# A change to a kernel

A Trainium2 kernel in raw Bass. Each change is traced through the code before it is run; then its result is given, and at the end why.

## The inputs

From the reference program:

~~~python
D_MODEL = 1024
BATCH = 1
SEQ = 256
DEPTH = 2
CTX_LEN = 256
GRID_W = 64
GLA_HEADS = 4
GLA_DK = 64
GLA_DV = 128
GLA_KW = GLA_HEADS * GLA_DK
GLA_VW = GLA_HEADS * GLA_DV
DECAY_RANK = 16
GATE_NORMALIZER = 16.0
CHUNK = 64
CONV_CH = D_MODEL - GLA_VW
CONV_K = 3
MIX_W = GLA_VW + CONV_CH
PROJ_SIZES = (GLA_KW, GLA_KW, GLA_VW, GLA_VW, DECAY_RANK, DECAY_RANK, CONV_CH, CONV_CH, CONV_CH)
PROJ_W = sum(PROJ_SIZES)
D_FF = 2816
N_EXPERTS = 8
TOP_K = 2
D_FF_EXPERT = 3584
N_DENSE = (DEPTH + 1) // 2
N_MOE = DEPTH // 2
EPS = 1e-6
kernel_name = "hybrid_gla_shortconv_moe_dit"
_drawn_inputs = setup_inputs
def setup_inputs(seed: int = 0) -> dict:
    key = jax.random.key(seed)
    ks = iter(jax.random.split(key, 32))
    nrm = lambda shape, scale: jax.random.normal(next(ks), shape, jnp.float32) * scale
    gain = lambda shape: 1.0 + nrm(shape, 0.02)
    d = D_MODEL
    return {
        "x": nrm((BATCH, SEQ, d), 1.0),
        "c": nrm((BATCH, d), 1.0),
        "ctx": nrm((BATCH, CTX_LEN, d), 1.0),
        "c_ctx": nrm((d,), 1.0),
        "w_mod": nrm((DEPTH, d, 6 * d), d ** -0.5),
        "b_mod": nrm((DEPTH, 6 * d), 0.02),
        "g_mix_pre": gain((DEPTH, d)),
        "g_mix_post": gain((DEPTH, d)),
        "w_in": nrm((DEPTH, d, PROJ_W), d ** -0.5),
        "w_decay": nrm((DEPTH, 2, DECAY_RANK, GLA_KW), DECAY_RANK ** -0.5),
        "b_decay": nrm((DEPTH, 2, GLA_KW), 0.5),
        "gla_norm": gain((DEPTH, GLA_DV)),
        "conv_w": nrm((DEPTH, CONV_K, CONV_CH), CONV_K ** -0.5),
        "w_out": nrm((DEPTH, MIX_W, d), MIX_W ** -0.5),
        "g_ffn_pre": gain((DEPTH, d)),
        "g_ffn_post": gain((DEPTH, d)),
        "w1": nrm((N_DENSE, d, D_FF), d ** -0.5),
        "w3": nrm((N_DENSE, d, D_FF), d ** -0.5),
        "w2": nrm((N_DENSE, D_FF, d), D_FF ** -0.5),
        "w_router": nrm((N_MOE, d, N_EXPERTS), d ** -0.5),
        "e_w1": nrm((N_MOE, N_EXPERTS, d, D_FF_EXPERT), d ** -0.5),
        "e_w3": nrm((N_MOE, N_EXPERTS, d, D_FF_EXPERT), d ** -0.5),
        "e_w2": nrm((N_MOE, N_EXPERTS, D_FF_EXPERT, d), D_FF_EXPERT ** -0.5),
    }
def setup_inputs(seed=0):
    import zlib
    import numpy as np
    out = dict(_drawn_inputs(seed))
    spreads = {}
    factors = {'gla_norm': 4.047}
    for name, (base, spread) in spreads.items():
        noise = np.random.default_rng([zlib.crc32(name.encode()), seed]).standard_normal(out[name].shape)
        drawn = base * np.exp(spread * noise) if base else spread * noise
        out[name] = __import__('jax').numpy.asarray(drawn.astype(out[name].dtype))
    for name, factor in factors.items():
        out[name] = (out[name] * factor).astype(out[name].dtype)
    return out
~~~

## The kernel

This version passes the check below. Parts that the changes do not touch are left out, as marked.

~~~python
from contextlib import ExitStack
from itertools import islice
import numpy as np
import concourse.bass as bass
from concourse import mybir
F32 = mybir.dt.float32
BF16 = mybir.dt.bfloat16
F32R = mybir.dt.float32r
I32 = mybir.dt.int32
U8 = mybir.dt.uint8
ALU = mybir.AluOpType
ACT = mybir.ActivationFunctionType
LOG_AND_EXP = "natural_log_exp_and_others"
AX_X = mybir.AxisListType.X
P = 128
D = 1024
KD = D // P
CTX, SEQ = 256, 256
TOK = CTX + SEQ
TT = SEQ // P
DEPTH = 2
HEADS, DK, DV = 4, 64, 128
# ... lines 23 to 30 left out
JF = DFF // P
NE = 8
DFE = 3584
# ... lines 34 to 47 left out
RINGW = ROWS_AT + 1024
UNITS = 2 * JF
PAIRS = KD // 2
IN_UNITS = []
# ... lines 52 to 56 left out
IN_AT_UNIT = {unit: u for u, unit in enumerate(IN_UNITS)}
BLK = 512
NB = DFE // BLK
PIECES = 6
# ... lines 61 to 74 stand in the diff
    eng.br_cond(chosen < FEW + 1, f"{tag}_few0", f"{tag}_wide0")
    nc.switch_bb(f"{tag}_wide0", parent=root)
    eng.br_cond(chosen < P + 1, f"{tag}_mid0", f"{tag}_big0")
# ... lines 78 to 124 left out
    turn = [0]
# ... lines 126 to 153 left out
        blocks = range(4) if L == 0 else range(2, 4)
# ... lines 155 to 225 left out
def hybrid_backbone(nc, x, c, ctx_in, c_ctx, w_mod, b_mod, g_mix_pre, g_mix_post, w_in, w_decay, b_decay, gla_norm,
# ... lines 227 to 231 left out
    for n, (name, bank, chunks) in enumerate(uses):
# ... lines 233 to 242 left out
    for half in range(2):
# ... lines 244 to 254 left out
    with ExitStack() as stack:
        def sb(name, shape, dt=F32):
            return stack.enter_context(nc.sbuf_tensor(name, shape, dt))
        def sem(name):
            return stack.enter_context(nc.semaphore(name))
# ... lines 260 to 263 left out
        ring, ring_r = sb_twice("ring", [P, RINGW])
# ... lines 265 to 273 left out
        ident = sb("ident", [P, P])
# ... lines 275 to 290 left out
        ps = [stack.enter_context(nc.psum_tensor(f"ps{i}", [P, 512], F32)) for i in range(8)]
# ... lines 292 to 323 left out
        xsel = part(2048, KD, P)
        xsel_high = part(0, KD, P, of=work_r)
        xsel_low = part(1024, KD, P, of=work_r)
        xsel2 = part(JF * TOK + 1024, KD, P)
        yslot = part(5120, 2, D)
# ... lines 329 to 333 left out
        yacc = part(3072, TT, D)
        gate_diag, gate_rows = xT[:, :, 0:P], xT[:, :, P:2 * P]
        esg = part(10240, 2, BLK)
        slotno = part(13312, 256)
        before = part(13568, P)
        tie = part(13696, NE * NE)
        rank_words = part(13760, 2, TT, NE * NE)
# ... lines 341 to 346 stand in the diff
        highs = [x_low[:, 0:4, :].rearrange("p a b -> p (a b)"), x_low[:, 4:8, :].rearrange("p a b -> p (a b)"),
                 norms_r[:, 2:6, :].rearrange("p a b -> p (a b)")]
# ... lines 349 to 360 left out
        def slot(name, of=ring):
# ... lines 362 to 409 left out
        piece_in = [sem(f"piece_in{i}") for i in range(ESLOTS)]
        piece_free = [sem(f"piece_free{i}") for i in range(ESLOTS)]
        high_ready = sem("high_ready")
# ... lines 413 to 421 left out
        swt_ready = sem("swt_ready")
        swt_done = sem("swt_done")
# ... lines 424 to 429 stand in the diff
        eh_ready = sem("eh_ready")
        y_ready = sem("y_ready")
        y_vector = sem("y_vector")
# ... lines 433 to 450 left out
        for name, tiles in sums:
# ... lines 452 to 474 left out
        def unit_weights(u, of=ring):
# ... lines 476 to 480 left out
        def in_chunk(u):
            kind, L, i = IN_UNITS[u]
            return ("wo", L, i // 4) if kind == "y" else (kind, L)
        def in_words(u, of=ring):
            kind, L, i = IN_UNITS[u]
# ... lines 486 to 493 left out
        def wait_used(eng, u):
            kind, L, i = IN_UNITS[u]
            if IN_UNITS[u] in PAIR_UNITS:
                eng.wait_ge(pair_used, PAIR_UNITS.index(IN_UNITS[u]) + 1)
            elif kind == "qk":
                wait_tile(eng, ("k", L, RT - 1))
            elif kind == "v":
                wait_tile(eng, ("v", L, NG - 1))
            else:
                wait_tile(eng, (kind, L, i))
        def wait_step_used(eng, d):
            if d % JF == JF - 1:
# ... lines 506 to 537 stand in the diff
            return w[0, expert, r0:r0 + tiles * P, a:a + n].rearrange("e (k p) n -> p (e k) n", p=P)
        def count_of(eng, e):
            if e == 0:
                return eng.value_load(cnt_i[0:1, 0:1], min_val=0, max_val=SEQ)
            if e == 1:
                eng.wait_ge(order_ready, 1)
            return eng.value_load(queue_i[0:1, 0, e:e + 1], min_val=0, max_val=SEQ)
        @block.sync
        def _(sp):
            for t in range(NG):
                src = ctx_in[0] if t < 2 else x[0]
                sp.dma_start(xrow[:, t, :], src[(t % 2) * P:(t % 2 + 1) * P, :]).then_inc(rows_in, 16)
            for ch in chunk_order:
# ... lines 551 to 555 left out
                kind = ch[0]
                dst = slot(ch)
# ... lines 558 to 565 left out
                elif kind == "wo":
                    sp.dma_start(d3, rows(w_out[ch[1]], 512 * ch[2], 512)).then_inc(full, 16)
                elif kind == "ff":
                    d4 = dst.rearrange("p (w k n) -> p w k n", w=2, k=KD)
                    sp.dma_start(d4[:, 0], rows(w1[0], 256 * ch[1], 256)).then_inc(full, 16)
                    sp.dma_start(d4[:, 1], rows(w3[0], 256 * ch[1], 256)).then_inc(full, 16)
                else:
                    k0 = 8 * ch[2]
                    nk = min(8, JF - k0)
                    src = rows(w2[0][k0 * P:(k0 + nk) * P], 512 * ch[1], 512)
                    sp.dma_start(d3[:, 0:nk], src).then_inc(full, 16)
            for e in range(NE):
                expert = slice(0, 1)
# ... lines 579 to 602 stand in the diff
                             osb[:, i // 2, (i % 2) * 512:(i % 2 + 1) * 512]).then_inc(stored, 16)
            sp.wait_ge(stored, 64)
# ... lines 605 to 619 left out
        def _(pe):
# ... lines 621 to 978 left out
            def add_slots(e, y, w, tiles):
                for t, half in SUMS:
                    if t == 0:
                        pe.wait_ge(y_vector if half else y_scalar, STEPS * (e + 1))
                    elif half == 1 and e + 1 < NE:
                        pe.wait_ge(swt_done, e + 2)
                    for s in range(tiles):
                        ins = pe.matmul(ps[(2, 3, 6, 7)[2 * t + half]][:], w(s, half)[:, t * P:(t + 1) * P],
                                        y(s, half), start=(s == 0), stop=(s == tiles - 1))
# ... lines 988 to 1050 stand in the diff
                turn(NB - 1)
                down(NB - 2, (1,))
                down(NB - 1).then_inc(y_ready, STEPS)
            def few_end(e):
                H = FEW
                add_slots(e, lambda s, half: yslot[H * half:H * half + H, 0, 0:512],
# ... lines 1057 to 1066 stand in the diff
                            cols = slice(q * BLK, (q + 1) * BLK)
                            pe.matmul(outs[q], high[q], w_high_[:, cols], start=q < first, stop=False,
                                      skip_group_check=True)
                            ins = pe.matmul(outs[q], low[q], w_high_[:, cols], start=False, stop=False,
                                            skip_group_check=True)
                        if part_ is parts[-1]:
                            ins.then_inc(high_used, 1)
                        pe.wait_ge(low_ready, n + 1)
                        for q in part_:
                            ins = pe.matmul(outs[q], high[q], w_low_[:, q * BLK:(q + 1) * BLK], start=False,
# ... lines 1077 to 1100 stand in the diff
                    pe.wait_ge(eh_ready, e * STEPS + 2 * b + 2)
# ... lines 1102 to 1108 stand in the diff
                                            ((0, 2), (1, 3)) if b == NB - 1 and i == 1 else (range(4),))
                    return ins
# ... lines 1111 to 1126 stand in the diff
                    turn_weights(e + 1)
                down(NB - 1)
                add_slots(e, lambda s, half: yslot[:, 0, half * 512:(half + 1) * 512],
                          lambda s, half: swt[:, e % 2, :], 1)
            def big(e):
                pe.sem_inc(high_used, PER)
# ... lines 1133 to 1136 left out
                for half in range(2):
                    acc = ps[4 + half]
                    for j in range(4):
                        m = 4 * half + j
                        for t in range(TT):
                            ins = pe.matmul(acc[:, j * P:(j + 1) * P], htok[:, t, m * P:(m + 1) * P],
                                            selg[:, e % 2, t, P:2 * P], start=(t == 0), stop=(t == TT - 1))
                    ins.then_inc(extra_ready, 1)
                for t in range(TT):
# ... lines 1146 to 1190 stand in the diff
                pe.wait_ge(y_vector, STEPS * (e + 1))
                add_slots(e, lambda s, half: yslot[:, s, half * 512:(half + 1) * 512],
                          lambda s, half: swt2[:, :] if s else swt[:, e % 2, :], 2)
# ... lines 1194 to 1207 left out
        def _(act):
# ... lines 1209 to 1360 left out
                wait_tile(act, ("P", L, len(LEVELS), 3))
# ... lines 1362 to 1428 left out
            for i in range(2):
                wait_tile(act, ("gate", i))
                drains(act.copy(gate_rows[:, 4 * i:4 * i + 4, :],
# ... lines 1432 to 1434 left out
            for i in range(4):
                wait_tile(act, ("ht", i))
                drains(act.copy(htok[:, i // 2, (i % 2) * 512:(i % 2 + 1) * 512], bank(("ht", i))[:]), ("ht", i))
            act.wait_ge(route_ready, 1)
            def take_gather(e, to):
                act.wait_ge(gather_ready, 2 * e + 2)
                act.copy(to[:, 4:8, :], ps[5][:].rearrange("p (m t) -> p m t", m=4)).then_inc(xsel_scalar, 1)
            def few(e):
# ... lines 1443 to 1501 stand in the diff
                for n, (t, half) in enumerate(SUMS):
                    i = 2 * t + half
# ... lines 1504 to 1507 left out
                act.activation(token_sums[:, 4:6], token_sums[:, 4:6], ACT.Ln, scale=1.0 / D,
# ... lines 1509 to 1513 left out
        def _(dve):
# ... lines 1515 to 1553 left out
            def low_part(dst, src, high):
                return dve.tensor_tensor(dst, src, high, ALU.subtract)
# ... lines 1556 to 1717 left out
                        wait_tile(dve, ("P", L, s - 1, 3))
# ... lines 1719 to 1781 left out
                wait_tile(dve, ("P", L, len(LEVELS) - 1, 3))
# ... lines 1783 to 2005 left out
            def take_gather(e):
                dve.wait_ge(gather_ready, 2 * e + 1)
                src = ps[4][:].rearrange("p (m t) -> p m t", m=4)
# ... lines 2009 to 2021 left out
            def few(e):
                H = FEW
                dve.sem_inc(extra_done, 3)
                dve.sem_inc(low_ready, PER)
                dve.sem_inc(eh_low_ready, STEPS)
                dve.sem_inc(xsel_low_ready, 1)
                dve.wait_ge(swt_done, e + 1)
                dve.tensor_copy(swt_up[H:2 * H, :], swt[0:H, e % 2, :])
                for b in range(NB):
                    dve.wait_ge(esg_ready, e * STEPS + 2 * b + 2)
                    if b >= 2:
                        dve.wait_ge(turn_ready, e * STEPS + 2 * (b - 2) + 2)
# ... lines 2034 to 2040 stand in the diff
                    take_gather(e + 1)
                    take_weights(e + 1)
            def few_end(e):
                H = FEW
                dve.wait_ge(y_ready, STEPS * (e + 1))
                dve.tensor_copy(yslot[H:2 * H, 0, 0:512], ps[0][H:2 * H, :]).then_inc(y_vector, STEPS)
                add_slots(e)
            def mid(e):
# ... lines 2049 to 2064 stand in the diff
                    low_part(eh_low[:, b % 2, :], ps[6 + b % 2][:],
                             eh_high[:, b % 2, :].bitcast(F32)).then_inc(eh_low_ready, 2)
                for n in range(PER + 2):
                    if n == 2:
# ... lines 2069 to 2084 stand in the diff
                dve.wait_ge(y_ready, STEPS * (e + 1))
                dve.tensor_copy(yslot[:, 0, 512:1024], ps[1][:]).then_inc(y_vector, STEPS)
                add_slots(e)
            def big(e):
                dve.sem_inc(low_ready, PER)
                dve.sem_inc(eh_low_ready, STEPS)
                dve.sem_inc(xsel_low_ready, 1)
                for half in range(2):
                    dve.wait_ge(extra_ready, 3 * e + half + 1)
                    dve.tensor_copy(xsel2[:, 4 * half:4 * half + 4, :],
# ... lines 2095 to 2122 stand in the diff
                add_slots(e)
            select(0)
            arrange()
            take_gather(0)
            take_weights(0)
            def rest():
                def gate_row(i):
                    cols = slice((i % 2) * 512, (i % 2 + 1) * 512)
                    dve.wait_ge(sum_done, 4 * (NE - 1) + SUMS.index((i // 2, i % 2)) + 1)
                    dve.tensor_tensor(osb[:, i // 2, cols].rearrange("p (k n) -> p k n", k=4),
                                      yacc[:, i // 2, cols].rearrange("p (k n) -> p k n", k=4),
                                      gate_rows[:, 4 * (i % 2):4 * (i % 2) + 4, :], ALU.mult).then_inc(y_gated, 1)
# ... lines 2135 to 2142 left out
                for i in range(4):
                    cols = slice((i % 2) * 512, (i % 2 + 1) * 512)
# ... lines 2145 to 2166 left out
~~~

## The check

Each version is built for the chip and then run in the instruction-level simulator with its race detector on. The run must end, and the outputs must be finite and agree with the reference within bounds. A version can fail by a data race, a semaphore race, a deadlock, NaN or inf, wrong values, a read of memory that it has not written, or a refusal by the build. The simulator fills memory that was never written with NaN and refuses most reads of bytes that still belong to an earlier tile.

## Change 1, to the kernel above

~~~diff
--- before.py
+++ after.py
@@ -61,14 +61,26 @@
 PIECE = 4 * BLK
 ESLOTS = RINGW // PIECE
 FEW = 64
-GATE_UP = [(b, i) for b in range(NB) for i in range(4)]
-ORDER = sum([GATE_UP[4 * b:4 * b + 4] + [(b - 1, 4), (b - 1, 5)] * (b > 0) for b in range(NB)], [])
-ORDER += [(NB - 1, 4), (NB - 1, 5)]
+SPANS = [[b for b in (2 * s, 2 * s + 1) if b < NB] for s in range((NB + 1) // 2)]
+NS = len(SPANS)
+ROUNDS = [2 * KD // (4 // len(blocks)) for blocks in SPANS]
+def gate_up(s):
+    return [("gu", s, i) for i in range(ROUNDS[s])]
+def downs(s):
+    return [("dn", b, i) for b in SPANS[s] for i in range(2)]
+ORDER = sum([gate_up(s) + (downs(s - 1) if s else []) for s in range(NS)], []) + downs(NS - 1)
 PLACE = {piece: n for n, piece in enumerate(ORDER)}
 PER = len(ORDER)
 HIGHS = 3
 STEPS = 2 * NB
 SUMS = [(t, half) for half in range(2) for t in range(2)]
+def big_step(b, t):
+    blocks = SPANS[b // 2]
+    return 4 * (b // 2) + t * len(blocks) + b % 2
+gates_end = [("gu", s, ROUNDS[s] - 2) for s in range(NS)]
+ups_end = [("gu", s, ROUNDS[s] - 1) for s in range(NS)]
+turns_at = {("gu", s, ROUNDS[s] // 2 - 1): SPANS[s - 1] for s in range(1, NS)}
+turns_at["dn", NB - 3, 1] = SPANS[NS - 1]
 def lay_out(nc, eng, tag, count_of, few, few_end, mid, big, rest):
     root = nc.cur_bb
     chosen = count_of(eng, 0)
@@ -341,6 +353,8 @@
         spare_words = mixT[:, :, :].rearrange("p a b -> p (a b)")
         hid = spare_words[:, 0:2 * BLK].rearrange("p (a n) -> p a n", a=2)
         eh = spare_words[:, 2 * BLK:4 * BLK].rearrange("p (a n) -> p a n", a=2)
+        big_hid = spare_words[:, 0:4 * BLK].rearrange("p (a n) -> p a n", a=4)
+        big_eh = spare_words[:, 4 * BLK:8 * BLK].rearrange("p (a n) -> p a n", a=4)
         rounded_words = x_high[:, :, :].rearrange("p a b -> p (a b)")
         eh_high = rounded_words[:, 2 * BLK:4 * BLK].rearrange("p (a n) -> p a n", a=2)
         eh_low = rounded_words[:, 4 * BLK:6 * BLK].rearrange("p (a n) -> p a n", a=2)
@@ -424,6 +438,7 @@
         extra_ready = sem("extra_ready")
         extra_done = sem("extra_done")
         gu_ready = sem("gu_ready")
+        egate_ready = sem("egate_ready")
         esg_ready = sem("esg_ready")
         hid_ready = sem("hid_ready")
         turn_ready = sem("turn_ready")
@@ -506,32 +521,41 @@
                 wait_tile(eng, ("y2", 4 * (d // JF) + 3))
             else:
                 eng.wait_ge(w2_used, d - d // JF + 1)
-        def piece(e, b, i):
-            at_ = e * PER + PLACE[b, i]
+        def piece(e, key):
+            at_ = e * PER + PLACE[key]
             return at_ % ESLOTS, at_ // ESLOTS
-        def piece_words(e, b, i, of=ring):
-            s = piece(e, b, i)[0]
+        def piece_words(e, key, of=ring):
+            s = piece(e, key)[0]
             return of[:, s * PIECE:(s + 1) * PIECE]
-        def wait_piece(eng, e, b, i):
-            s, turn_ = piece(e, b, i)
+        def wait_piece(eng, e, key):
+            s, turn_ = piece(e, key)
             eng.wait_ge(piece_in[s], 16 * (turn_ + 1))
         free_count = [0] * ESLOTS
         freed_by = {}
         for e_ in range(NE):
-            for b_, i_ in ORDER:
-                s_ = piece(e_, b_, i_)[0]
-                if i_ == 3:
-                    freed_by[e_, b_, i_] = (gu_ready, e_ * STEPS + 2 * b_ + 2)
-                elif i_ == 5 and b_ == NB - 1:
-                    freed_by[e_, b_, i_] = (y_ready, STEPS * (e_ + 1))
+            for key_ in ORDER:
+                s_ = piece(e_, key_)[0]
+                kind_, n_, i_ = key_
+                if kind_ == "gu" and i_ == ROUNDS[n_] - 2:
+                    freed_by[e_, key_] = (egate_ready, e_ * STEPS + 2 * SPANS[n_][-1] + 2)
+                elif kind_ == "gu" and i_ == ROUNDS[n_] - 1:
+                    freed_by[e_, key_] = (gu_ready, e_ * STEPS + 2 * SPANS[n_][-1] + 2)
+                elif key_ == ("dn", NB - 1, 1):
+                    freed_by[e_, key_] = (y_ready, STEPS * (e_ + 1))
                 else:
                     free_count[s_] += 1
-                    freed_by[e_, b_, i_] = (piece_free[s_], free_count[s_])
-        def frees(ins, e, b, i):
-            if freed_by[e, b, i][0] is piece_free[piece(e, b, i)[0]]:
-                ins.then_inc(piece_free[piece(e, b, i)[0]], 1)
+                    freed_by[e_, key_] = (piece_free[s_], free_count[s_])
+        def frees(ins, e, key):
+            if freed_by[e, key][0] is piece_free[piece(e, key)[0]]:
+                ins.then_inc(piece_free[piece(e, key)[0]], 1)
         def wait_free(eng, at_):
-            eng.wait_ge(*freed_by[(at_ // PER, *ORDER[at_ % PER])])
+            eng.wait_ge(*freed_by[at_ // PER, ORDER[at_ % PER]])
+        def gate_bank(b):
+            return ps[2 + b % 2]
+        def up_bank(b):
+            return ps[3] if len(SPANS[b // 2]) == 1 else ps[6 + b] if b < 2 else ps[4 + b % 2]
+        def narrow_bank(b):
+            return ps[(4 if b // 2 == 1 else 2) + b % 2]
         def rows(w, a, n):
             return w[:, a:a + n].rearrange("(k p) n -> p k n", p=P)
         def expert_rows(w, expert, r0, tiles, a, n):
@@ -579,24 +603,26 @@
                 if e:
                     sp.wait_ge(order_ready, 1)
                     expert = bass.ds(sp.value_load(queue_i[0:1, 1, e:e + 1], min_val=0, max_val=NE - 1), 1)
-                for b, i in ORDER:
-                    s, turn_ = piece(e, b, i)
+                for key in ORDER:
+                    s, turn_ = piece(e, key)
                     if turn_ == 0 and s < 2 * SLOTS:
                         sp.wait_ge(tile_ready, chunk_last[last_chunk[s // 2]] + 1)
                     elif turn_ == 0:
                         wait_tile(sp, ("mcol", 1, 11) if s == ESLOTS - 1 else ("y", 1, KD - 1))
                     else:
-                        wait_free(sp, e * PER + PLACE[b, i] - ESLOTS)
-                    dst = piece_words(e, b, i)
-                    if i < 4:
-                        k0 = 4 * (i // 2)
+                        wait_free(sp, e * PER + PLACE[key] - ESLOTS)
+                    dst = piece_words(e, key)
+                    kind, n, i = key
+                    if kind == "gu":
+                        tiles = 4 // len(SPANS[n])
+                        width = PIECE // tiles
                         w = e_w3 if i % 2 else e_w1
-                        sp.dma_start(dst.rearrange("p (k n) -> p k n", k=4),
-                                     expert_rows(w, expert, k0 * P, 4, b * BLK, BLK)).then_inc(piece_in[s], 16)
+                        src = expert_rows(w, expert, (i // 2) * tiles * P, tiles, 2 * BLK * n, width)
+                        sp.dma_start(dst.rearrange("p (k n) -> p k n", k=tiles), src).then_inc(piece_in[s], 16)
                     else:
-                        r0 = b * BLK + (i - 4) * 2 * P
-                        sp.dma_start(dst.rearrange("p (k n) -> p k n", k=2),
-                                     expert_rows(e_w2, expert, r0, 2, 0, D)).then_inc(piece_in[s], 16)
+                        r0 = n * BLK + i * 2 * P
+                        src = e_w2[0, expert, r0:r0 + 2 * P, :].rearrange("e (p k) n -> p (e k n)", k=2)
+                        sp.dma_start(dst, src).then_inc(piece_in[s], 16)
             for i in range(4):
                 wait_drained(sp, ("out", i))
                 sp.dma_start(out[0, (i // 2) * P:(i // 2 + 1) * P, (i % 2) * 512:(i % 2 + 1) * 512],
@@ -988,63 +1014,75 @@
                     ins.then_inc(sum_ready, 1)
                 if e + 1 < NE:
                     gather(e + 1, 1)
+            def every_second(a, j):
+                return a.rearrange("p (i c q) -> p i q c", i=2, q=2)[:, j // 2, j % 2]
             def few(e):
                 H = FEW
                 x = xsel
                 pe.sem_inc(extra_ready, 3)
                 pe.sem_inc(high_used, PER)
-                def hidden(b, half):
-                    acc = ps[2 + b % 2]
-                    if half == 0 and b >= 2:
-                        pe.wait_ge(hid_ready, e * STEPS + 2 * (b - 2) + 2)
-                    for w in range(2):
-                        wait_piece(pe, e, b, 2 * half + w)
-                    for kk in range(4):
-                        k = 4 * half + kk
-                        for w in range(2):
-                            ins = pe.matmul(acc[H * w:H * w + H, :], x[:, k, 0:H],
-                                            piece_words(e, b, 2 * half + w)[:, kk * BLK:(kk + 1) * BLK],
-                                            start=(k == 0), stop=(k == KD - 1), skip_group_check=True)
-                            if kk == 3:
-                                frees(ins, e, b, 2 * half + w)
-                    if half == 1:
-                        ins.then_inc(gu_ready, 2)
+                def hidden(s, part_):
+                    blocks = SPANS[s]
+                    tiles = 4 // len(blocks)
+                    if part_ == 0 and s >= 2:
+                        pe.wait_ge(hid_ready, e * STEPS + 2 * (2 * s - 4 + len(blocks) - 1) + 2)
+                    half = ROUNDS[s] // 2
+                    for i in range(part_ * half, (part_ + 1) * half, 2):
+                        pair = [("gu", s, i + w) for w in range(2)]
+                        for key in pair:
+                            wait_piece(pe, e, key)
+                        for kk in range(tiles):
+                            k = (i // 2) * tiles + kk
+                            for n, b in enumerate(blocks):
+                                at_ = (kk * len(blocks) + n) * BLK
+                                for w in range(2):
+                                    ins = pe.matmul(narrow_bank(b)[H * w:H * w + H, :], x[:, k, 0:H],
+                                                    piece_words(e, pair[w])[:, at_:at_ + BLK],
+                                                    start=(k == 0), stop=(k == KD - 1), skip_group_check=True)
+                                    if kk == tiles - 1 and b == blocks[-1]:
+                                        frees(ins, e, pair[w])
+                                        if k == KD - 1:
+                                            ins.then_inc(gu_ready if w else egate_ready, 2 * len(blocks))
                 def turn(b):
                     pe.wait_ge(hid_ready, e * STEPS + 2 * b + 2)
                     if b >= 2:
                         pe.wait_ge(eh_ready, e * STEPS + 2 * (b - 2) + 2)
                     for q in range(2):
                         ins = pe.transpose(ps[6 + b % 2][:, q * P:(q + 1) * P],
-                                           hid[:, b % 2, q * P:(q + 1) * P], ident[:])
+                                           hid[:, b % 2, 0:2 * P].rearrange("p (c q) -> p q c", q=2)[:, q], ident[:])
                     ins.then_inc(turn_ready, 2)
                 def down(b, parts=(0, 1)):
                     pe.wait_ge(eh_ready, e * STEPS + 2 * b + 2)
                     for i in parts:
-                        wait_piece(pe, e, b, 4 + i)
+                        key = ("dn", b, i)
+                        wait_piece(pe, e, key)
                         for jj in range(2):
                             j = 2 * i + jj
                             for half in range(2):
                                 o = jj * D + half * BLK
                                 ins = pe.matmul(ps[0][H * half:H * half + H, :],
                                                 eh[:, b % 2, ((j % 2) * 2 + j // 2) * H:][:, 0:H],
-                                                piece_words(e, b, 4 + i)[:, o:o + BLK],
+                                                piece_words(e, key)[:, o:o + BLK],
                                                 start=(b == 0 and j == 0), stop=(b == NB - 1 and j == 3),
                                                 skip_group_check=True)
-                        frees(ins, e, b, 4 + i)
+                        frees(ins, e, key)
                     return ins
                 pe.wait_ge(xsel_vector, e + 1)
                 if e:
                     pe.wait_ge(sum_done, 4 * e)
-                for b in range(NB):
-                    hidden(b, 0)
-                    if b:
-                        turn(b - 1)
+                for s in range(NS):
+                    hidden(s, 0)
+                    if s:
+                        for b in SPANS[s - 1]:
+                            turn(b)
                     else:
                         pe.wait_ge(xsel_scalar, e + 1)
-                    hidden(b, 1)
-                    if b < NB - 1 and b:
-                        down(b - 1)
+                    hidden(s, 1)
+                    if s and s < NS - 1:
+                        for b in SPANS[s - 1]:
+                            down(b)
                 next_gather(e)
+                down(NB - 3)
                 down(NB - 2, (0,))
                 if e + 1 < NE:
                     turn_weights(e + 1)
@@ -1057,10 +1095,10 @@
                           lambda s, half: swt_up[H:2 * H, :] if half else swt[0:H, e % 2, :], 1)
             def mid(e):
                 pe.sem_inc(extra_ready, 3)
-                def piece_product(b, i, outs, high, low, first, last, parts=(range(4),)):
-                    n = e * PER + PLACE[b, i]
+                def piece_product(key, outs, high, low, first, last, parts=(range(4),)):
+                    n = e * PER + PLACE[key]
                     w_high_ = highs[n % HIGHS]
-                    w_low_ = piece_words(e, b, i, ring_r)
+                    w_low_ = piece_words(e, key, ring_r)
                     for part_ in parts:
                         pe.wait_ge(high_ready, n + 1)
                         for q in part_:
@@ -1077,24 +1115,31 @@
                                             stop=q >= 4 - last, skip_group_check=True)
                         if len(parts) > 1:
                             ins.then_inc(y_ready, STEPS // 2)
-                    frees(ins, e, b, i)
+                    frees(ins, e, key)
                     return ins
-                def hidden(b, half):
-                    if half == 0 and b >= 2:
-                        pe.wait_ge(hid_ready, e * STEPS + 2 * (b - 2) + 2)
-                    for w in range(2):
-                        ks = [4 * half + kk for kk in range(4)]
-                        ins = piece_product(b, 2 * half + w, [ps[2 + 2 * (b % 2) + w][:]] * 4,
+                def hidden(s, part_):
+                    blocks = SPANS[s]
+                    nb = len(blocks)
+                    tiles = 4 // nb
+                    half = ROUNDS[s] // 2
+                    for i in range(part_ * half, (part_ + 1) * half):
+                        if i == 0 and s:
+                            pe.wait_ge(esg_ready, e * STEPS + 2 * SPANS[s - 1][-1] + 2)
+                        if i == 1 and s >= 2:
+                            pe.wait_ge(hid_ready, e * STEPS + 2 * SPANS[s - 1][-1] + 2)
+                        bank_of_ = up_bank if i % 2 else gate_bank
+                        ks = [(i // 2) * tiles + q // nb for q in range(4)]
+                        ins = piece_product(("gu", s, i), [bank_of_(blocks[q % nb])[:] for q in range(4)],
                                             [xsel_high[:, k, :] for k in ks], [xsel_low[:, k, :] for k in ks],
-                                            1 if half == 0 else 0, 1 if half == 1 else 0)
-                    if half == 1:
-                        ins.then_inc(gu_ready, 2)
+                                            nb if i < 2 else 0, nb if i >= ROUNDS[s] - 2 else 0)
+                        if i >= ROUNDS[s] - 2:
+                            ins.then_inc(gu_ready if i % 2 else egate_ready, 2 * nb)
                 def turn(b):
                     pe.wait_ge(hid_ready, e * STEPS + 2 * b + 2)
                     if b >= 2:
                         pe.wait_ge(eh_low_ready, e * STEPS + 2 * (b - 2) + 2)
                     for j in range(4):
-                        ins = pe.transpose(ps[6 + b % 2][:, j * P:(j + 1) * P], hid[:, b % 2, j * P:(j + 1) * P],
+                        ins = pe.transpose(ps[6 + b % 2][:, j * P:(j + 1) * P], every_second(hid[:, b % 2, :], j),
                                            ident[:])
                     ins.then_inc(turn_ready, 2)
                 def down(b):
@@ -1102,7 +1147,7 @@
                     pe.wait_ge(eh_low_ready, e * STEPS + 2 * b + 2)
                     for i in range(2):
                         js = [2 * i + q // 2 for q in range(4)]
-                        ins = piece_product(b, 4 + i, [ps[q % 2][:] for q in range(4)],
+                        ins = piece_product(("dn", b, i), [ps[q % 2][:] for q in range(4)],
                                             [eh_high[:, b % 2, j * P:(j + 1) * P] for j in js],
                                             [eh_low[:, b % 2, j * P:(j + 1) * P] for j in js],
                                             2 if b == 0 and i == 0 else 0, 2 if b == NB - 1 and i == 1 else 0,
@@ -1111,16 +1156,19 @@
                 pe.wait_ge(xsel_vector, e + 1)
                 if e:
                     pe.wait_ge(sum_done, 4 * e)
-                for b in range(NB):
-                    hidden(b, 0)
-                    if b:
-                        turn(b - 1)
+                for s in range(NS):
+                    hidden(s, 0)
+                    if s:
+                        for b in SPANS[s - 1]:
+                            turn(b)
                     else:
                         pe.wait_ge(xsel_low_ready, e + 1)
-                    hidden(b, 1)
-                    if b < NB - 1 and b:
-                        down(b - 1)
+                    hidden(s, 1)
+                    if s and s < NS - 1:
+                        for b in SPANS[s - 1]:
+                            down(b)
                 next_gather(e)
+                down(NB - 3)
                 turn(NB - 1)
                 down(NB - 2)
                 if e + 1 < NE:
@@ -1146,45 +1194,58 @@
                     ins = pe.transpose(ps[7][:, t * P:(t + 1) * P], selw[:, e % 2, t, P:2 * P], ident[:])
                 ins.then_inc(extra_ready, 1)
                 pe.wait_ge(extra_done, 3 * (e + 1))
-                for b in range(NB):
-                    if b:
-                        pe.wait_ge(hid_ready, e * STEPS + 2 * b)
-                        pe.wait_ge(eh_ready, e * STEPS + 2 * b)
-                    for s in range(2):
-                        x = xsel2 if s else xsel
-                        for w in range(2):
-                            for half in range(2):
-                                wait_piece(pe, e, b, 2 * half + w)
-                                for kk in range(4):
-                                    k = 4 * half + kk
-                                    ins = pe.matmul(ps[2 + 2 * s + w][:], x[:, k, :],
-                                                    piece_words(e, b, 2 * half + w)[:, kk * BLK:(kk + 1) * BLK],
-                                                    start=(k == 0), stop=(k == KD - 1))
-                                if s == 1:
-                                    frees(ins, e, b, 2 * half + w)
-                        ins.then_inc(gu_ready, 1)
-                    for s in range(2):
-                        pe.wait_ge(hid_ready, e * STEPS + 2 * b + s + 1)
-                        for j in range(4):
-                            ins = pe.transpose(ps[6 + s][:, j * P:(j + 1) * P], hid[:, s, j * P:(j + 1) * P],
-                                               ident[:])
-                        ins.then_inc(turn_ready, 1)
-                    for s in range(2):
-                        pe.wait_ge(eh_ready, e * STEPS + 2 * b + s + 1)
-                        if b or s:
-                            pe.wait_ge(y_vector, e * STEPS + 2 * b + s)
-                        for i in range(2):
-                            wait_piece(pe, e, b, 4 + i)
-                            for jj in range(2):
-                                j = 2 * i + jj
-                                for half in range(2):
-                                    o = jj * D + half * BLK
-                                    ins = pe.matmul(ps[half][:], eh[:, s, j * P:(j + 1) * P],
-                                                    piece_words(e, b, 4 + i)[:, o:o + BLK],
-                                                    start=(j == 0), stop=(j == 3), skip_group_check=True)
-                            if s == 1 and i == 0:
-                                frees(ins, e, b, 4)
-                        ins.then_inc(y_ready, 1)
+                def down(s):
+                    for b in SPANS[s]:
+                        for t in range(2):
+                            pe.wait_ge(eh_ready, e * STEPS + big_step(b, t) + 1)
+                            if b or t:
+                                pe.wait_ge(y_vector, e * STEPS + 2 * b + t)
+                            for i in range(2):
+                                key = ("dn", b, i)
+                                wait_piece(pe, e, key)
+                                for jj in range(2):
+                                    j = 2 * i + jj
+                                    for half in range(2):
+                                        o = jj * D + half * BLK
+                                        ins = pe.matmul(ps[half][:], big_eh[:, 2 * t + b % 2, j * P:(j + 1) * P],
+                                                        piece_words(e, key)[:, o:o + BLK],
+                                                        start=(j == 0), stop=(j == 3), skip_group_check=True)
+                                if t == 1 and i == 0:
+                                    frees(ins, e, key)
+                            ins.then_inc(y_ready, 1)
+                def turn(s):
+                    for t in range(2):
+                        for b in SPANS[s]:
+                            pe.wait_ge(hid_ready, e * STEPS + big_step(b, t) + 1)
+                            pe.wait_ge(eh_ready, e * STEPS + big_step(b, t))
+                            for j in range(4):
+                                ins = pe.transpose(ps[6 + b % 2][:, j * P:(j + 1) * P],
+                                                   every_second(big_hid[:, 2 * t + b % 2, :], j), ident[:])
+                            ins.then_inc(turn_ready, 1)
+                for s in range(NS):
+                    nb = len(SPANS[s])
+                    tiles = 4 // nb
+                    for t in range(2):
+                        x = xsel2 if t else xsel
+                        if s or t:
+                            pe.wait_ge(hid_ready, e * STEPS + big_step(SPANS[s][0], t))
+                        for i in range(ROUNDS[s]):
+                            key = ("gu", s, i)
+                            wait_piece(pe, e, key)
+                            for q in range(4):
+                                k = (i // 2) * tiles + q // nb
+                                acc = ps[2 + 2 * (i % 2) + q % nb]
+                                ins = pe.matmul(acc[:], x[:, k, :], piece_words(e, key)[:, q * BLK:(q + 1) * BLK],
+                                                start=(k == 0), stop=(k == KD - 1))
+                            if t == 1:
+                                frees(ins, e, key)
+                            if t == 1 and i == ROUNDS[s] - 2:
+                                ins.then_inc(egate_ready, 2 * nb)
+                        ins.then_inc(gu_ready, nb)
+                    if s:
+                        down(s - 1)
+                    turn(s)
+                down(NS - 1)
                 next_gather(e)
                 if e + 1 < NE:
                     turn_weights(e + 1)
@@ -1443,59 +1504,62 @@
                 H = FEW
                 act.sem_inc(high_ready, PER)
                 take_gather(e, xsel)
-                for b in range(NB):
-                    act.wait_ge(gu_ready, e * STEPS + 2 * b + 2)
-                    if b >= 2:
-                        act.wait_ge(hid_ready, e * STEPS + 2 * (b - 2) + 2)
-                    act.activation(esg[H:2 * H, b % 2, :], ps[2 + b % 2][0:H, :], ACT.Silu).then_inc(esg_ready, 2)
-                    act.wait_ge(turn_ready, e * STEPS + 2 * b + 2)
-                    act.copy(eh[:, b % 2, 0:256], ps[6 + b % 2][:, 0:256]).then_inc(eh_ready, 2)
+                for blocks in SPANS:
+                    for b in blocks:
+                        act.wait_ge(gu_ready, e * STEPS + 2 * b + 2)
+                        if b >= 2:
+                            act.wait_ge(hid_ready, e * STEPS + 2 * (b - 2) + 2)
+                        act.activation(esg[H:2 * H, b % 2, :], narrow_bank(b)[0:H, :], ACT.Silu).then_inc(esg_ready, 2)
+                    for b in blocks:
+                        act.wait_ge(turn_ready, e * STEPS + 2 * b + 2)
+                        act.copy(eh[:, b % 2, 0:256], ps[6 + b % 2][:, 0:256]).then_inc(eh_ready, 2)
             def few_end(e):
                 act.wait_ge(y_ready, STEPS * (e + 1))
                 act.copy(yslot[0:FEW, 0, 0:512], ps[0][0:FEW, :]).then_inc(y_scalar, STEPS)
             def mid(e):
                 def split(n):
                     if n < PER:
-                        b, i = ORDER[n]
                         at_ = e * PER + n
-                        wait_piece(act, e, b, i)
+                        wait_piece(act, e, ORDER[n])
                         if at_ >= HIGHS:
                             act.wait_ge(high_used, at_ - HIGHS + 1)
                             act.wait_ge(low_ready, at_ - HIGHS + 1)
-                        act.copy(highs[at_ % HIGHS], piece_words(e, b, i)).then_inc(high_ready, 1)
+                        act.copy(highs[at_ % HIGHS], piece_words(e, ORDER[n])).then_inc(high_ready, 1)
                 def gate(b):
-                    act.wait_ge(gu_ready, e * STEPS + 2 * b + 2)
+                    act.wait_ge(egate_ready, e * STEPS + 2 * b + 2)
                     if b >= 2:
                         act.wait_ge(hid_ready, e * STEPS + 2 * (b - 2) + 2)
-                    act.activation(esg[:, b % 2, :], ps[2 + 2 * (b % 2)][:], ACT.Silu).then_inc(esg_ready, 2)
+                    act.activation(esg[:, b % 2, :], gate_bank(b)[:], ACT.Silu).then_inc(esg_ready, 2)
                 def turned(b):
                     act.wait_ge(turn_ready, e * STEPS + 2 * b + 2)
                     act.copy(eh_high[:, b % 2, :], ps[6 + b % 2][:]).then_inc(eh_ready, 2)
                 for n in range(PER + 2):
                     if n == 2:
                         take_gather(e, xsel_high)
-                    if n == PER - 1:
-                        turned(NB - 1)
                     split(n)
                     used = ORDER[n - 2] if n >= 2 else None
-                    if used is not None and used[1] == 3:
-                        gate(used[0])
-                    if used is not None and used[1] == 1 and used[0]:
-                        turned(used[0] - 1)
+                    if used in gates_end:
+                        for b in SPANS[used[1]]:
+                            gate(b)
+                    if used in turns_at:
+                        for b in turns_at[used]:
+                            turned(b)
                 act.wait_ge(y_ready, STEPS * e + STEPS // 2)
                 act.copy(yslot[:, 0, 0:512], ps[0][:]).then_inc(y_scalar, STEPS)
             def big(e):
                 act.sem_inc(high_ready, PER)
                 take_gather(e, xsel)
-                for b in range(NB):
-                    for s in range(2):
-                        act.wait_ge(gu_ready, e * STEPS + 2 * b + s + 1)
-                        if b:
-                            act.wait_ge(hid_ready, e * STEPS + 2 * (b - 1) + s + 1)
-                        act.activation(esg[:, s, :], ps[2 + 2 * s][:], ACT.Silu).then_inc(esg_ready, 1)
-                    for s in range(2):
-                        act.wait_ge(turn_ready, e * STEPS + 2 * b + s + 1)
-                        act.copy(eh[:, s, :], ps[6 + s][:]).then_inc(eh_ready, 1)
+                for blocks in SPANS:
+                    for t in range(2):
+                        for b in blocks:
+                            act.wait_ge(gu_ready, e * STEPS + big_step(blocks[-1], t) + 1)
+                            if big_step(b, t) >= 2:
+                                act.wait_ge(hid_ready, e * STEPS + big_step(b, t) - 1)
+                            act.activation(esg[:, b % 2, :], ps[2 + b % 2][:], ACT.Silu).then_inc(esg_ready, 1)
+                    for t in range(2):
+                        for b in blocks:
+                            act.wait_ge(turn_ready, e * STEPS + big_step(b, t) + 1)
+                            act.copy(big_eh[:, 2 * t + b % 2, :], ps[6 + b % 2][:]).then_inc(eh_ready, 1)
                 act.sem_inc(y_scalar, STEPS)
             def rest():
                 act.preload_act_table_set(LOG_AND_EXP)
@@ -2034,7 +2098,7 @@
                     for q in range(2):
                         cols = slice(q * 256, (q + 1) * 256)
                         dve.tensor_tensor(hid[H * q:H * q + H, b % 2, 0:256], esg[H:2 * H, b % 2, cols],
-                                          ps[2 + b % 2][H:2 * H, cols], ALU.mult).then_inc(hid_ready, 1)
+                                          narrow_bank(b)[H:2 * H, cols], ALU.mult).then_inc(hid_ready, 1)
                     if b == 1 and e + 1 < NE:
                         select(e + 1)
                 if e + 1 < NE:
@@ -2049,16 +2113,16 @@
                 dve.sem_inc(extra_done, 3)
                 def split(n):
                     if n < PER:
-                        b, i = ORDER[n]
                         at_ = e * PER + n
                         dve.wait_ge(high_ready, at_ + 1)
-                        low_part(piece_words(e, b, i, ring_r), piece_words(e, b, i),
+                        low_part(piece_words(e, ORDER[n], ring_r), piece_words(e, ORDER[n]),
                                  highs[at_ % HIGHS].bitcast(F32)).then_inc(low_ready, 1)
                 def gate(b):
                     dve.wait_ge(esg_ready, e * STEPS + 2 * b + 2)
+                    dve.wait_ge(gu_ready, e * STEPS + 2 * b + 2)
                     if b >= 2:
                         dve.wait_ge(turn_ready, e * STEPS + 2 * (b - 2) + 2)
-                    dve.tensor_tensor(hid[:, b % 2, :], esg[:, b % 2, :], ps[3 + 2 * (b % 2)][:],
+                    dve.tensor_tensor(hid[:, b % 2, :], esg[:, b % 2, :], up_bank(b)[:],
                                       ALU.mult).then_inc(hid_ready, 2)
                 def turned(b):
                     dve.wait_ge(eh_ready, e * STEPS + 2 * b + 2)
@@ -2069,16 +2133,16 @@
                         dve.wait_ge(xsel_scalar, e + 1)
                         low_part(xsel_low[:, 4:8, :], ps[5][:].rearrange("p (m t) -> p m t", m=4),
                                  xsel_high[:, 4:8, :].bitcast(F32)).then_inc(xsel_low_ready, 1)
-                    if n == PER - 1:
-                        turned(NB - 1)
                     split(n)
                     used = ORDER[n - 2] if n >= 2 else None
-                    if used is not None and used[1] == 3:
-                        gate(used[0])
-                    if used == (2, 0) and e + 1 < NE:
+                    if used in ups_end:
+                        for b in SPANS[used[1]]:
+                            gate(b)
+                    if used == ("gu", 1, 5) and e + 1 < NE:
                         select(e + 1)
-                    if used is not None and used[1] == 1 and used[0]:
-                        turned(used[0] - 1)
+                    if used in turns_at:
+                        for b in turns_at[used]:
+                            turned(b)
                 if e + 1 < NE:
                     take_gather(e + 1)
                     take_weights(e + 1)
@@ -2095,28 +2159,35 @@
                                     ps[4 + half][:].rearrange("p (m t) -> p m t", m=4)).then_inc(extra_done, 1)
                 dve.wait_ge(extra_ready, 3 * e + 3)
                 dve.tensor_copy(swt2, ps[7][:, 0:SEQ]).then_inc(extra_done, 1)
-                for b in range(NB):
-                    for s in range(2):
-                        dve.wait_ge(esg_ready, e * STEPS + 2 * b + s + 1)
-                        if b:
-                            dve.wait_ge(turn_ready, e * STEPS + 2 * (b - 1) + s + 1)
-                        dve.tensor_tensor(hid[:, s, :], esg[:, s, :], ps[3 + 2 * s][:],
-                                          ALU.mult).then_inc(hid_ready, 1)
-                    for s in range(2):
-                        dve.wait_ge(y_ready, e * STEPS + 2 * b + s + 1)
-                        if b:
-                            dve.wait_ge(y_vector, e * STEPS + 2 * (b - 1) + s + 1)
-                        for half in range(2):
-                            y = yslot[:, s, half * 512:(half + 1) * 512]
-                            if b == 0:
-                                ins = dve.tensor_copy(y, ps[half][:])
-                            else:
-                                ins = dve.tensor_tensor(y, y, ps[half][:], ALU.add)
-                        ins.then_inc(y_vector, 1)
-                    if b < NB - 1:
-                        dve.sem_inc(piece_free[piece(e, b, 5)[0]], 1)
-                    if b == 1 and e + 1 < NE:
+                def add(s):
+                    for b in SPANS[s]:
+                        for t in range(2):
+                            dve.wait_ge(y_ready, e * STEPS + 2 * b + t + 1)
+                            if b:
+                                dve.wait_ge(y_vector, e * STEPS + 2 * (b - 1) + t + 1)
+                            for half in range(2):
+                                y = yslot[:, t, half * 512:(half + 1) * 512]
+                                if b == 0:
+                                    ins = dve.tensor_copy(y, ps[half][:])
+                                else:
+                                    ins = dve.tensor_tensor(y, y, ps[half][:], ALU.add)
+                            ins.then_inc(y_vector, 1)
+                        if b < NB - 1:
+                            dve.sem_inc(piece_free[piece(e, ("dn", b, 1))[0]], 1)
+                for s, blocks in enumerate(SPANS):
+                    for t in range(2):
+                        for b in blocks:
+                            dve.wait_ge(esg_ready, e * STEPS + big_step(b, t) + 1)
+                            if s:
+                                dve.wait_ge(turn_ready, e * STEPS + big_step(b - 2, t) + 1)
+                            up = ps[4 + b % 2]
+                            dve.tensor_tensor(big_hid[:, 2 * t + b % 2, :], esg[:, b % 2, :], up[:],
+                                              ALU.mult).then_inc(hid_ready, 1)
+                    if s:
+                        add(s - 1)
+                    if s == 1 and e + 1 < NE:
                         select(e + 1)
+                add(NS - 1)
                 if e + 1 < NE:
                     take_gather(e + 1)
                     take_weights(e + 1)
~~~

### Trace

1. The diff, hunk by hunk.
 - Constants: `SPANS` groups the blocks, `ROUNDS` sets pieces per span, and `ORDER`, `PER`, `big_step`, `gates_end`, `ups_end` and `turns_at` follow.
 - `big_hid` and `big_eh` are new views of `mixT`.
 - `egate_ready` is a new semaphore.
 - The piece helpers take a key; `freed_by` gains `egate_ready`; `gate_bank`, `up_bank` and `narrow_bank` choose PSUM banks.
 - Sync: weight DMAs change width, and `e_w2` rows are split as `(p k)`.
 - PE: `few`, `mid` and `big` loop over spans; transposes take every second column.
 - ACT: the gate and eh loops go by span, and mid waits on `egate_ready`.
 - DVE: few reads `narrow_bank`, mid reads `up_bank`, and big adds one span late.

2. Sizes. `big_step(6, t)` = 12 + t and `STEPS` = 14 fit NB = 3584/512 = 7. SPANS = [0,1],[2,3],[4,5],[6]; NS = 4; ROUNDS = 8, 8, 8, 4. Piece numbers: gu0 0-7, gu1 8-15, dn0/dn1 16-19, gu2 20-27, dn2/dn3 28-31, gu3 32-35, dn4/dn5 36-39, dn6 40-41. PER = 42, equal to the old 28 + 14, so every `sem_inc(..., PER)` still balances.

3. Do the weight DMAs match the matmuls? For a pair, tiles = 2 and width = 1024, so a piece is 2·1024 = 2048 words. In few, `at_ = (kk * len(blocks) + n) * BLK` selects tile kk, block n. In mid, q//nb selects the tile and q%nb the block. For span 3, tiles = 4 and width = 512, starting at column 3072. These agree.

4. Does the new row order of `e_w2` match eh? Piece i, word half jj, partition p holds row 256i + 2p + jj. `every_second(a, j)` gives columns 256(j//2) + 2c + j%2, which is the same row for j = 2i + jj. In few, the transpose for q puts parity q at column q·128, with the two 256-column halves at 0 and H; the matmul reads `((j%2)*2 + j//2)*H`. The values line up.

5. Semaphore totals. Few adds 2·len(blocks) to `gu_ready` and to `egate_ready` at k = 7: 4+4+4+2 = 14. Mid adds 2·nb on each, also 14. Big adds nb twice to `gu_ready` and 2·nb once to `egate_ready`, 14 each. The two keys that `freed_by` assigns to those semaphores take no `piece_free` increment, since `frees` tests for it. Totals agree across paths.

6. Mid banks. Gate banks are ps2/ps3. Up banks are ps6/ps7 for span 0, ps4/ps5 for spans 1 and 2, and ps3 for block 6. Before gu1 i = 0, PE waits `esg_ready` for block 1, which frees ps2/ps3. `turn(0)` into ps6 and `turn(1)` into ps7 each wait for their own `hid_ready`, after DVE read those banks. Span 2 at i = 1 waits hid of block 3, freeing ps4/ps5. Span 3 at i = 0 waits `esg_ready` for block 5, and at i = 1 hid of block 5, before ps3. Mid is ordered.

7. Can mid deadlock? ACT runs gate(0) and gate(1) at n = 8, after `split(8)`, which needs product 5 used; PE product 8 needs those gates, while the gates need product 6. DVE makes hid(0), hid(1) at n = 9; PE turns come after product 11. ACT turns blocks 0 and 1 at n = 13, whose split needs product 10 used. At the end, `turns_at["dn", 4, 1]` is piece 37, so `turned(6)` runs at n = 39; hid(6) came at n = 37, and PE does `down(4)` before `turn(6)`. No cycle appears.

8. Big. PE before s = 0, t = 1 waits `hid_ready` 2; before s = 1, t = 0 it waits 4; before s = 3 it waits 12, then 13. Each means all earlier products have been read from ps2 to ps5. `turn` waits `eh_ready` for every earlier step before writing ps6/ps7. `down(s - 1)` precedes `turn(s)`, so `big_eh` is not overwritten under its readers. `big_hid` is rewritten only after `turn_ready` of block b - 2. The views end at word 8·512 = 4096; the shape of `mixT` is in an omitted line.

9. Few banks, by `narrow_bank`: `(4 if b // 2 == 1 else 2) + b % 2`. Span 0 uses ps2, ps3; span 1 uses ps4, ps5; span 2 uses ps2, ps3; span 3 (b // 2 = 3) uses ps2. Spans 2 and 3 are neighbours and both use ps2, so which wait guards that reuse?

10. The wait is `pe.wait_ge(hid_ready, e * STEPS + 2 * (2 * s - 4 + len(blocks) - 1) + 2)`.
 - Span 1 has no wait, but ps4/ps5 were drained: `xsel_vector` at the start and `xsel_scalar` after `hidden(0, 0)`.
 - s = 2: 2·(0 + 1) + 2 = 4, so blocks 0 and 1 are read. Right for ps2/ps3.
 - s = 3: 2·(2 + 0) + 2 = 6, so blocks 0 to 2 are read. Block 2 was in ps4. The bank being written, ps2, holds block 4, whose reads are known only at `hid_ready` = 10.

11. Could another wait on PE order block 4's readers before `hidden(3, 0)`? PE's sequence is `hidden(2,0)`, `turn(2)`, `turn(3)`, `hidden(2,1)` (raising `gu_ready` to 12), `down(2)`, `down(3)`, `hidden(3,0)`. The downs wait `eh_ready` at most 8, that is, ACT's copy for block 3. ACT goes to `narrow_bank(4)` only after that copy: it waits `gu_ready` 10, then runs Silu from ps2[0:64]. DVE multiplies from ps2[64:128] after `esg_ready` 10. No PE wait covers either. `turn(4)`, which waits `hid_ready` 10, stands after `hidden(3, 0)`.

12. Could the weight ring supply the order? gu3 pieces 32-33 wait for the piece ESLOTS earlier. In few, `freed_by` entries are raised by PE matmuls (`piece_free`, `egate_ready`, `gu_ready`, `y_ready`), and sync waits on nothing from DVE or ACT for those slots beyond the first lap. ESLOTS is not printed, but no such entry carries block 4's read. Nothing closes the gap.

13. What does PE write there? For i = 0, k = 0, `start=True` puts block 6 into ps2[0:64] and ps2[64:128], the same bytes and quadrants that ACT and DVE read for block 4. The Trainium skill's PSUM page says an engine pair on one bank and quadrant raises a collision, and that separate engines need a semaphore. The matmuls of `down(2)` and `down(3)` give the readers time, so the numbers may well come out right; time is not an order.

14. Is few run? It serves counts up to 64. With 256 tokens and two choices among 8 experts the mean is exactly 64, so at least one expert has at most 64.

15. Remaining few places. `next_gather` writes ps4 after the turns waited hid of blocks 4 and 5, which covers 2 and 3. `eh` slot 0 for block 4 is written after `turn(4)`, behind `down(2)` on PE. Both are ordered.

16. Weighing. The arithmetic, totals, mid and big hold as far as they are printed. The fault found is the stale wait of few at span 3: threshold 6 where ps2 needs 10. It exists on every schedule that runs few, and a detector of unordered accesses should report PE's block 6 matmul against ACT's or DVE's block 4 read of ps2. The forecast is a data race.

Verdict before the run: it fails with a data race (chance of passing: 9 in 100).

### Result

The version failed with a data race.

~~~text
PsumBankConflict: PSUM bank conflict (core 0): PE WRITE(ps2) and the earlier Activation READ(ps2) both use PSUM bank 2, partitions 0-31, and nothing orders them: the earlier instruction is Activation instruction #504 and engine PE is only synchronized with Activation instructions through #503.
Prior Instruction I-22009 : ACT Activation out=[dt.float32@work_set+927744:[[14336, 64], [1, 512]]] in=[dt.float32@ps2_set:[[512, 64], [1, 512]], 0, 1, 0] func=ActivationFunctionType.Silu  update:S[esg_ready]+=2
Current Instruction I-12625 :  PE Matmult wait:S[piece_in3]>=112 out=[dt.float32@ps2_set:[[512, 64], [1, 512]]] in=[dt.float32@ring_set+4096:[[24576, 128], [1, 512]], dt.float32@work_set+2048:[[14336, 128], [1, 64]]] start_tensor_calc=True stop_tensor_calc=False tile_size=(128, 64) tile_position=(0, 0) 
~~~

## Trying a fix

Step 10 found it. `piece_in3` at 112 with ring offset 4096 identifies pieces 74 and 75: expert 1, `gu3`. Activation #504 is block 4's Silu into `esg` slot 0. The wait must name the last block in the same bank; moving block 6 to ps4 would meet `next_gather`.

~~~diff
--- before.py
+++ after.py
@@ -1026,5 +1026,6 @@
                     tiles = 4 // len(blocks)
                     if part_ == 0 and s >= 2:
-                        pe.wait_ge(hid_ready, e * STEPS + 2 * (2 * s - 4 + len(blocks) - 1) + 2)
+                        held = max(c for c in range(blocks[0]) for b in blocks if narrow_bank(c) is narrow_bank(b))
+                        pe.wait_ge(hid_ready, e * STEPS + 2 * held + 2)
                     half = ROUNDS[s] // 2
                     for i in range(part_ * half, (part_ + 1) * half, 2):
~~~

The threshold stays 4 for span 2 and becomes 10 for span 3. DVE's block 4 multiply follows ACT's Silu through `esg_ready`, so this one wait orders both readers of ps2. It needs only span 2's products and turns 2 and 3, which PE issues earlier, so no cycle appears. The remaining risk is a later fault in mid or big that the stop at expert 1 kept from view, or one in left-out lines. Chance of passing: 77 in 100.

The patched version passed the check.

The run confirms that the longer wait is enough under the simulator's race detector; the patched version was not run on a chip. It cures the fault and adds only the order needed: PE can no longer start block 6 while block 4 is being read, but it need not wait for DVE's multiply of block 5. The spans and `narrow_bank` stay. The turns also wait a fixed distance back, for block b - 2, and there it is right, because `ps[6 + b % 2]` serves every second block. The body of `next_gather` is left out; that it writes ps4 is inferred from `take_gather`, which reads ps4 after `gather_ready`.

## Why change 1 failed

The PSUM page of the Trainium skill decides the harm: a TensorE write that overlaps a ScalarE or VectorE access of one bank and quadrant raises an error and can corrupt the read, so a bank needs a semaphore before its reuse. Before the change, banks alternated with `2 + b % 2` and the guard named block b - 2, the bank's last user. Whether the accesses overlap on a chip was not run.

The trace in hindsight. The forecast was right, and by the real cause. Steps 9 to 11 decided it, and they hold: the shared ps2, the threshold 6 against the needed 10, and PE's waits ending at `eh_ready` 8.

Step 12 left ESLOTS open. The message's 24576-word row gives 12 slots, so piece 74 waits on piece 62, which is piece 20 of e = 1 and is freed by a PE matmul through `piece_free`. The ring therefore supplied no order. The message also settles that `few` runs, which step 14 argued by the mean.

Step 8 left the shape of `mixT` to an omitted line; the patched version was built and passed with those views as they are, but nothing printed shows that its run took `big`. Step 13's remark that the numbers "may well come out right" was a guess that no run tests.

To carry over. When a change alters which block uses which PSUM bank, find for each write the block that last used that bank, and check that a wait, direct or through another engine, orders that block's readers before the write. A wait on a fixed distance back serves only where the banks repeat at that distance or a longer one.
